# A change to a kernel

A Trainium2 kernel in raw Bass. Each change is traced through the code before it is run; then its result is given, and at the end why.

## The inputs

From the reference program:

~~~python
D_MODEL = 1024
BATCH = 1
SEQ = 1024
DEPTH = 2
DEC_BATCH = 8
DEC_SEQ = 16
PAST_LEN = 512
CHUNK = 64
HEAD_DIM = 64
D_MIX = D_MODEL
H_M = 4
GROUP_HEADS = (D_MIX // HEAD_DIM - H_M) // 3
H_A = GROUP_HEADS
H_B = GROUP_HEADS
H_C = GROUP_HEADS
W_A = H_A * HEAD_DIM
W_B = H_B * HEAD_DIM
W_C = H_C * HEAD_DIM
W_M = H_M * HEAD_DIM
ROT_DIM = HEAD_DIM // 4
ROPE_THETA = 500000.0
H_IDX = 4
D_IDX = HEAD_DIM
TOPK_MAX = 256
Q_BLOCK = 128
BAND_CHUNKS = 8
BAND = BAND_CHUNKS * CHUNK
REL_CLIP = 128
N_MEM = 256
EPS = 1e-6
F32 = jnp.float32
IN_SPLITS = (('a_q', W_A), ('a_k', HEAD_DIM), ('a_v', HEAD_DIM), ('a_qi', H_IDX * D_IDX), ('a_ki', D_IDX),
             ('a_wi', H_IDX), ('a_g', W_A),
             ('b_q', W_B), ('b_k', W_B), ('b_v', W_B), ('b_f', H_B), ('b_g', W_B),
             ('c_q', W_C), ('c_k', W_C), ('c_v', W_C), ('c_g', W_C),
             ('m_q', W_M), ('m_g', W_M))
D_IN = sum(size for _, size in IN_SPLITS)
def setup_inputs(seed: int = 0) -> dict:
    key = jax.random.key(seed)
    ks = jax.random.split(key, 24)
    nrm = lambda k, shape, s=1.0: s * jax.random.normal(k, shape, F32)
    c_keep = min(BAND, PAST_LEN)
    return {
        'x_prompt': nrm(ks[0], (BATCH, SEQ, D_MODEL)),
        'x_sample': nrm(ks[1], (DEC_BATCH, DEC_SEQ, D_MODEL)),
        'cache_a_k': nrm(ks[2], (DEPTH, DEC_BATCH, PAST_LEN, HEAD_DIM)),
        'cache_a_v': nrm(ks[3], (DEPTH, DEC_BATCH, PAST_LEN, HEAD_DIM)),
        'cache_a_kidx': nrm(ks[4], (DEPTH, DEC_BATCH, PAST_LEN, D_IDX)),
        'cache_b_k': nrm(ks[5], (DEPTH, DEC_BATCH, PAST_LEN, H_B, HEAD_DIM)),
        'cache_b_v': nrm(ks[6], (DEPTH, DEC_BATCH, PAST_LEN, H_B, HEAD_DIM)),
        'cache_b_logf': jax.nn.log_sigmoid(nrm(ks[7], (DEPTH, DEC_BATCH, PAST_LEN, H_B))),
        'cache_c_k': nrm(ks[8], (DEPTH, DEC_BATCH, c_keep, H_C, HEAD_DIM)),
        'cache_c_v': nrm(ks[9], (DEPTH, DEC_BATCH, c_keep, H_C, HEAD_DIM)),
        'cache_mem_k': nrm(ks[10], (DEPTH, DEC_BATCH, N_MEM, H_M, HEAD_DIM)),
        'cache_mem_v': nrm(ks[11], (DEPTH, DEC_BATCH, N_MEM, H_M, HEAD_DIM)),
        'mem_prompt': nrm(ks[12], (BATCH, N_MEM, D_MODEL)),
        'w_in': nrm(ks[13], (DEPTH, D_MODEL, D_IN), D_MODEL ** -0.5),
        'w_out': nrm(ks[14], (DEPTH, D_MIX, D_MODEL), D_MIX ** -0.5),
        'g_norm': 1.0 + nrm(ks[15], (DEPTH, D_MODEL), 0.01),
        'b_f': nrm(ks[16], (DEPTH, H_B), 0.1),
        'c_bias': nrm(ks[17], (DEPTH, H_C, 2 * REL_CLIP + 1), 0.1),
        'g_mem': 1.0 + nrm(ks[18], (DEPTH, D_MODEL), 0.01),
        'w_mem_kv': nrm(ks[19], (DEPTH, D_MODEL, 2 * W_M), D_MODEL ** -0.5),
        'g_final': 1.0 + nrm(ks[20], (D_MODEL,), 0.01),
    }
def setup_inputs(seed=0):
    import zlib
    import numpy as np
    out = dict(_drawn_inputs(seed))
    spreads = {}
    factors = {'cache_b_logf': 3.803, 'g_norm': 5.109, 'c_bias': 8.0, 'g_mem': 5.677, 'g_final': 5.894}
    for name, (base, spread) in spreads.items():
        noise = np.random.default_rng([zlib.crc32(name.encode()), seed]).standard_normal(out[name].shape)
        drawn = base * np.exp(spread * noise) if base else spread * noise
        out[name] = __import__('jax').numpy.asarray(drawn.astype(out[name].dtype))
    for name, factor in factors.items():
        out[name] = (out[name] * factor).astype(out[name].dtype)
    return out
~~~

## The kernel

This version passes the check below. Parts that the changes do not touch are left out, as marked.

~~~python
from contextlib import ExitStack
import numpy as np
import concourse.bass as bass
from concourse import mybir
F32 = mybir.dt.float32
ALU = mybir.AluOpType
ACT = mybir.ActivationFunctionType
P = 128
D = 1024
KT = D // P
SEQ = 1024
NT = SEQ // P
ST_ = NT
TILES = list(range(NT + 1))
TOK = SEQ + P
DEPTH = 2
NORMS = NT + 1 + 2
R, STEPS = 8, 16
PAIRS = R // 2
PAST = 512
H, HD = 4, 64
W = H * HD
MEM = 256
TOPK_P = min(256, SEQ // 4)
TOPK_S = min(256, (PAST + STEPS) // 4)
ROT = 8
EPS = 1e-6
NEG = -1.0e30
TAKEN = -3.0e38
SKEYS = PAST + P
CHUNKS = ["A1", "mm", "B1", "B2", "C1", "C2", "M1", "A2", "O0", "O1"]
BRANCHES = "BCMA"
UNITS = {"B": ["B1", "B2"], "C": ["C1", "C2"], "M": ["M1"], "A": ["A2"]}
RING = 5
AHEAD = 2
PHASES = ["B", "C", "MA"]
LAG = 2
SPARE_UNIT = {"B1": 7.0, "C1": 7.0, "A2": 5.6}
SPARE_OTHER = 5.8
SPARE_ITEM = [0.05, 1.0]
GCOL = {"A": 0, "B": W, "C": 2 * W, "M": 3 * W}
XL = 767
C_ID, C_TRI, C_CM, C_FULL, C_CAUS, C_SELT, C_SEL, C_PM, C_HM, C_ROPE = np.cumsum(
    [0, 128, 128, 256, 224, 224, 128, 32, 4, 4]).tolist()
NCONST = C_ROPE + 9 * 16
SEL_TILES = [t for t in range(NT) if (t + 1) * P > TOPK_P]
SC_OFF = {t: sum(u + 1 for u in SEL_TILES if u < t) * P for t in SEL_TILES + [ST_]}
FILL = -TOPK_S % 8
SC_W = SC_OFF[ST_] + SKEYS + FILL
def chunk_tiles(c):
    return [0, 1] if c == "mm" else TILES
def key_tiles(br, t):
    return {"A": range(t + 1), "B": range(t + 1), "C": range(max(0, t - 4), t + 1), "M": range(2)}[br]
def attention_items(br, t):
    j = t - (NT - PAIRS if br == "A" else 0)
    return [(br, h, t) for h in range(H)] + ([(br, j, f"s{j}")] if 0 <= j < PAIRS else [])
def is_sample(item):
    return isinstance(item[2], str)
def blocks(item):
    if is_sample(item):
        return 2 if item[0] == "M" else 5
    return len(key_tiles(item[0], item[2]))
def topk_rounds():
    out = []
    pairs = list(zip(SEL_TILES[0::2], SEL_TILES[1::2]))
    for pair in pairs[:2] + [(ST_,)] + pairs[2:]:
        n = (TOPK_S + FILL if pair == (ST_,) else TOPK_P) // 8
        out += [tuple((t, i, i == n - 1) for t in pair) for i in range(n)]
    return out
def layer_order():
# ... lines 71 to 77 left out
    def select(time):
        spare[0] += time
        while rounds and spare[0] > 0:
            x = rounds.pop(0)
            o.append(("K", x))
            spare[0] -= sum(cost(t) for t, _, _ in x)
# ... lines 84 to 104 left out
    def turn_last():
        if unit[0]:
            c, t = unit[0]
            o.append(("TR", c, t))
            if t == ST_ and c in ("C1", "M1"):
                o.append(("Q", (c[0], 0, "s0")))
            unit[0] = None
    def project(c, t):
        if o[-1][0] != "P" and since[0] < len(pushed):
            turn_last()
        since[0] = len(pushed)
        select(SPARE_UNIT.get(c, SPARE_OTHER))
        o.append(("P", c, t))
        turn_last()
        unit[0] = (c, t)
# ... lines 120 to 137 left out
    queue = []
    def attend(keep):
        while len(queue) > keep:
            push(queue.pop(0))
    for phase in PHASES:
        chunks = [c for br in phase for c in UNITS[br]]
        for t in [ST_] + TILES[:NT]:
# ... lines 145 to 155 left out
                if t == ST_:
                    attend(len(queue) // 2 if n == 0 else 0)
                else:
                    attend(LAG if n else (len(queue) + LAG) // 2)
            new = [attention_items(br, t) for br in phase] if t < NT else []
            while any(new):
                queue += [x.pop(0) for x in new if x]
    turn_last()
    others = [("OT", t, g) for t in TILES for g in range(2)]
    while queue or pushed[-4:] != [None] * 4:
        push(queue.pop(0) if queue else None)
        if others[0][1] < NT - 1:
            o.append(others.pop(0))
# ... lines 169 to 175 left out
    def __init__(self, sem, events, worth=lambda e: 1, credit=0):
        self.sem, self.credit, self.upto = sem, credit, {}
        n = 0
        for e in events:
            assert e not in self.upto, e
            n += worth(e)
            self.upto[e] = n
        self.layer = n
        self.list = list(events)
    def at(self, event):
        return self.credit + self.upto[event]
    def before(self, n):
        return self.credit + (self.upto[self.list[n - 1]] if n else 0)
class Units:
    def __init__(self, sem, name, aps, uses):
        n = len(aps)
        self.aps, self.slot = aps, {u: i % n for i, u in enumerate(uses)}
        self.filled = [Signal(sem(f"{name}{k}_filled"), uses[k::n]) for k in range(n)]
        self.emptied = [Signal(sem(f"{name}{k}_emptied"), uses[k::n], credit=1) for k in range(n)]
        self.index = {u: i // n for i, u in enumerate(uses)}
    def ap(self, use):
        return self.aps[self.slot[use]]
    def fill(self, use):
        return self.filled[self.slot[use]]
    def empty(self, use):
        return self.emptied[self.slot[use]]
    def free(self, use):
        return self.empty(use).before(self.index[use])
def encoder(nc, d):
    order = layer_order()
    items = [s[1] for s in order if s[0] == "S"]
    with ExitStack() as ctx:
        def sb(name, *shape):
            return ctx.enter_context(nc.sbuf_tensor(name, [P] + list(shape), F32))
        def sem(name):
            return ctx.enter_context(nc.semaphore(name))
        hT = sb("hT", KT, TOK)
        wring = sb("wring", 2, KT * 512)
        qT = sb("qT", H, TOK)
        kA = sb("kA", 2, TOK)
        kv = sb("kv", H * TOK)
        kT = kv[:, 0:2 * TOK].rearrange("p (g c) -> p g c", g=2)
        vX = kv[:, 2 * TOK:].rearrange("p (t c) -> p t c", c=W)
        gain = kv[:, 0:D]
        qTA = kv[:, :].rearrange("p (h c) -> p h c", h=H)
        vA = sb("vA", 9, HD)
        gate = sb("gate", 9, W)
        bias = sb("bias", H * 5 * P + SKEYS)
        gateA = bias[:, 0:(NT + 1) * W].rearrange("p (t c) -> p t c", c=W)
        gains = bias[:, 0:2 * D].rearrange("p (n c) -> p n c", n=2)
        halves = bias[:, 0:2 * D].rearrange("p (h c) -> p h c", h=H)
# ... lines 227 to 236 left out
        con = sb("con", NCONST + 1)
        qs = sb("qs", 2, P)
        qsA = qs[:, 0, :]
# ... lines 240 to 252 left out
        psS = ctx.enter_context(nc.psum_tensor("psS", [P, 2, 1024], F32))
        psT = ctx.enter_context(nc.psum_tensor("psT", [P, 2, 512], F32))
        psX = ctx.enter_context(nc.psum_tensor("psX", [P, 2, 512], F32))
        ident = con[:, C_ID:C_ID + P]
# ... lines 257 to 279 left out
        S = Units(sem, "scores", [psS[:, k, :] for k in range(2)], s_uses)
        T = Units(sem, "turned", [psT[:, k, :] for k in range(2)], t_uses)
        X = Units(sem, "acc", [psX[:, k, :] for k in range(2)], x_uses)
# ... lines 283 to 301 left out
        v_stored = Signal(sem("v_stored"), [u for u in [("mm", 0), ("mm", 1)] + v_units], lambda e: 16)
# ... lines 303 to 326 left out
        cdmas = lambda u: 2 if u[1] == "k" and (u[0][0] == "is" or u[0][1][0] == "A") else 1
        cache_loaded = [Signal(sem(f"cache{k}_loaded"), [u for u in cache_loads if cslot[u] == k],
                               lambda u: 16 * cdmas(u)) for k in range(RING)]
        early = lambda x: x[2] < NT // 2
        b_items = [x for x in items if x[0] == "B" and not is_sample(x) and not early(x)]
        last_early = [x for x in items if x[0] == "B" and not is_sample(x) and early(x)][-1]
        zeroed = Signal(sem("queries_zeroed"), ["A"])
        halves_loaded = Signal(sem("bias_halves_loaded"), ["B"], lambda e: 16)
        pbias = [Signal(sem(f"prompt_bias{k}_loaded"), b_items[k::2], lambda e: 16) for k in range(2)]
        strips_loaded = Signal(sem("strips_loaded"), ["C"], lambda e: 16)
        sbias_loads = [("B", j) for j in range(PAIRS)] + [("C", 0)]
        sbias = Signal(sem("sample_bias_loaded"), sbias_loads, lambda e: 32)
        tmask = Signal(sem("token_mask_loaded"), ["m"], lambda e: 16)
# ... lines 340 to 360 left out
        last_prompt = {br: (br, H - 1, NT - 1) for br in BRANCHES}
        last_sample = {br: (br, PAIRS - 1, f"s{PAIRS - 1}") for br in BRANCHES}
        before = {"B": None, "C": "B", "M": "C"}
        def wait(eng, signal, event):
            eng.wait_ge(signal.sem, signal.at(event))
        def rows(ap, l, per_layer, first, n):
            return ap[bass.ds(l * per_layer + first, n), :]
        scratch = gate[:, 0:4, :].rearrange("p a b -> p (a b)")
        def queries(br):
            return qTA if br == "A" else qT
        def gates(br):
            return gateA if br == "A" else gate
        def buf(n):
            return work[:, n % 2, :]
        def turned_buf(n):
            return work[:, 2 + n % 2, :]
        n_item = {x: n for n, x in enumerate(items)}
        def next_layer(eng, name):
            eng.drain().then_inc(layer_over, 1)
            eng.wait_ge(go[name], 1)
            eng.sem_clear(go[name])
        block = ctx.enter_context(nc.Block())
        @block.sync
        def _(sp):
# ... lines 385 to 388 left out
            def load_chunk(l, c):
                n = CHUNKS.index(c)
                if n >= 2:
                    last = [s for s in order if s[0] == "P" and s[1] == CHUNKS[n - 2]][-1]
                    wait(sp, X.fill(last), last)
                sp.dma_start(wring[:, n % 2, :], rows(d["w"], l, len(CHUNKS) * P, n * P, P)
                             ).then_inc(w_loaded[n % 2].sem, 16)
# ... lines 396 to 437 left out
                def cache_upto(l, n):
                    while nxt[0] < n:
                        load_cache(l, cache_loads[nxt[0]])
                        nxt[0] += 1
# ... lines 442 to 480 left out
        def _(pe):
            pe.wait_ge(s_const, 16)
            pe.wait_ge(s_zero, 1)
            def turn(out, src):
                return pe.transpose(out, src, ident)
            with pe.Fori(0, DEPTH) as l:
                for s in order:
                    k = s[0]
                    if k == "turn":
                        n = s[1]
                        wait(pe, normed, n)
                        pe.wait_ge(S.empty(s).sem, S.free(s))
                        if n >= 2:
                            wait(pe, h_act, n - 2)
# ... lines 495 to 497 left out
                    elif k == "P":
# ... lines 499 to 504 left out
                        if c == "O0":
                            wait(pe, merged, ("OA", t))
                        pe.wait_ge(X.empty(s).sem, X.free(s))
                        w = 456 if c == "A1" else 512
                        wv = wring[:, n % 2, :].rearrange("p (k c) -> p k c", k=KT)
# ... lines 510 to 516 left out
                    elif k == "TR" and s in T.slot:
                        c, t = s[1:]
                        wait(pe, worked if c in ("A1", "A2") else staged, (c, t))
                        pe.wait_ge(T.empty(s).sem, T.free(s))
                        src = stage[:, slot_of[(c, t)], :]
                        nb = {"A1": 3, "B1": 4, "C1": 4}.get(c, 2)
                        for b in range(nb):
                            mm = turn(T.ap(s)[:, b * P:(b + 1) * P], src[:, b * P:(b + 1) * P])
                        mm.then_inc(T.fill(s).sem, 1)
                    elif k == "ip":
                        _, t, h = s
                        wait(pe, turned, ("A1", 8))
                        pe.wait_ge(S.empty(s).sem, S.free(s))
                        L = (t + 1) * P
                        for c0 in range(0, L, 512):
                            mm = pe.matmul(S.ap(s)[:, c0:min(L, c0 + 512)], qT[:, h, t * P:(t + 1) * P],
                                           kA[:, 0, c0:min(L, c0 + 512)], start=True, stop=True)
                        mm.then_inc(S.fill(s).sem, 1)
                    elif k == "wrow":
                        wait(pe, wmask_ready, "w")
                        pe.wait_ge(X.empty(s).sem, X.free(s))
                        pe.matmul(X.ap(s)[:, 0:16], con[:, C_SELT:C_SELT + P], wmask[:, :], start=True, stop=True
                                  ).then_inc(X.fill(s).sem, 1)
                    elif k == "is":
                        j = s[1]
                        wait(pe, qs_ready, s)
                        wait(pe, cache_loaded[cslot[(s, "k", None)]], (s, "k", None))
                        pe.wait_ge(S.empty(s).sem, S.free(s))
                        kc = cache[:, cslot[(s, "k", None)], :]
                        for r in range(2):
# ... lines 547 to 550 left out
                    elif k == "iw":
                        j = s[1]
                        wait(pe, relued, ("is", j))
                        wait(pe, scored, ("wrow",))
                        pe.wait_ge(S.empty(s).sem, S.free(s))
                        r = buf(n_work[("is", j)])
                        o = S.ap(s)[32 * j:32 * j + 32, :]
                        pe.matmul(o[:, 0:PAST], wsel[:, j, :], r[:, 0:PAST], start=True, stop=True)
                        pe.matmul(o[:, PAST:SKEYS], wsel[:, j, :], r[:, PAST:SKEYS], start=True, stop=True
                                  ).then_inc(S.fill(s).sem, 1)
                    elif k == "S":
                        br, h, t = s[1]
                        o = S.ap(s)
                        wait(pe, turned, ({"A": "A2", "M": "M1"}.get(br, br + "1"), ST_ if is_sample(s[1]) else t))
                        pe.wait_ge(S.empty(s).sem, S.free(s))
                        if is_sample(s[1]):
                            wait(pe, qs_ready, s)
# ... lines 568 to 592 left out
                                        pe.matmul(o[:, n:SKEYS], qs[:, g, :], kT[:, g, SEQ:TOK], start=(g == 0), stop=False)
                                    base = C_CAUS if br == "B" else C_FULL
                                    mm = pe.matmul(o[:, n:SKEYS], ident, con[:, base + 96 - 32 * j:base + 96 - 32 * j + P],
                                                   start=False, stop=True)
                            mm.then_inc(S.fill(s).sem, 1)
                        else:
                            kb = key_tiles(br, t)
                            keys = {"A": kA[:, 1, :], "B": kT[:, h // 2, :], "C": kT[:, h // 2, :], "M": mK[:, h // 2, :]}[br]
                            k0, L = kb[0] * P, len(kb) * P
                            q = queries(br)[:, h, t * P:(t + 1) * P]
                            plain = L - P if br == "B" else L
                            for c0 in range(0, plain, 512):
                                c1 = min(plain, c0 + 512)
                                mm = pe.matmul(o[:, c0:c1], q, keys[:, k0 + c0:k0 + c1], start=True, stop=True)
                            if br == "B":
                                pe.matmul(o[:, plain:L], q, keys[:, k0 + plain:k0 + L], start=True, stop=False)
                                mm = pe.matmul(o[:, plain:L], ident, con[:, C_TRI:C_TRI + P], start=False, stop=True)
                            mm.then_inc(S.fill(s).sem, 1)
                    elif k == "T":
                        wait(pe, probs, s[1])
                        p = buf(n_item[s[1]])
                        nb = blocks(s[1])
                        for g in range((nb + 3) // 4):
                            u = (s, g)
                            pe.wait_ge(T.empty(u).sem, T.free(u))
                            for b in range(4 * g, min(nb, 4 * g + 4)):
                                mm = turn(T.ap(u)[:, (b - 4 * g) * P:(b - 4 * g + 1) * P], p[:, b * P:(b + 1) * P])
                            mm.then_inc(T.fill(u).sem, 1)
                    elif k == "V":
# ... lines 622 to 624 left out
                        wait(pe, pt_act, s[1])
                        pe.wait_ge(X.empty(s).sem, X.free(s))
                        if br in "BC":
                            wait(pe, staged, (br + "2", ST_ if is_sample(s[1]) else t))
                        o = X.ap(s)
                        if is_sample(s[1]):
# ... lines 631 to 652 left out
                    elif k == "R":
                        j = s[1][1]
                        wait(pe, om_ready, s[1])
                        pe.wait_ge(X.empty(s).sem, X.free(s))
                        pe.matmul(X.ap(s)[32 * j:32 * j + 32, 0:W], con[:, C_SEL:C_SEL + 32],
                                  turned_buf(n_item[s[1]])[:, 0:W], start=True, stop=True).then_inc(X.fill(s).sem, 1)
                    elif k == "OT":
                        g = s[2]
                        wait(pe, o_loaded[g], s)
                        pe.wait_ge(T.empty(s).sem, T.free(s))
                        for b in range(3):
                            mm = turn(T.ap(s)[:, b * P:(b + 1) * P], stage[:, g, b * P:(b + 1) * P])
                        mm.then_inc(T.fill(s).sem, 1)
                    elif k == "OA":
                        t = s[1]
                        wait(pe, gated, last_sample["A"] if t == ST_ else ("A", H - 1, t))
                        pe.wait_ge(T.empty(s).sem, T.free(s))
                        for b in range(2):
                            mm = turn(T.ap(s)[:, b * P:(b + 1) * P], gateA[:, t, b * P:(b + 1) * P])
# ... lines 672 to 674 left out
        def _(act):
            def root(t, sem_, count):
                nc.scalar.activation(scratch, xs[:, t, :], ACT.Square, accum_out=final[:, 0, t:t + 1]).then_inc(sem_, 1)
                act.wait_ge(sem_, count)
                return nc.scalar.activation(final[:, 1, t:t + 1], final[:, 0, t:t + 1], ACT.Sqrt,
                                            scale=1.0 / D, bias=con[:, NCONST:NCONST + 1])
# ... lines 681 to 685 left out
            with act.Fori(0, DEPTH) as l:
                for s in order:
                    k = s[0]
                    if k == "norm" and s[1] >= AHEAD:
# ... lines 690 to 692 left out
                        else:
                            wait(act, mem_loaded[n - NT - 1], n)
                        src = xs[:, n, :] if n <= ST_ else work[:, n % 4, :]
                        nc.scalar.activation(scratch, src, ACT.Square, accum_out=rstd[:, 0, n:n + 1]
# ... lines 697 to 716 left out
                    elif k == "P" and s[1][0] != "O":
# ... lines 718 to 740 left out
                        else:
# ... lines 742 to 744 left out
                            elif c == "A2":
                                wait(act, logits, last_prompt["C"])
                            elif t == ST_:
                                wait(act, X.fill(("P", "mm", 1)), ("P", "mm", 1))
                                act.wait_ge(v_stored.sem, v_stored.at(("mm", 1)))
                            if c == "C2" and t in (ST_, 0):
                                use = ("V", (last_sample if t == ST_ else last_prompt)["B"])
                                wait(act, X.fill(use), use)
                                wait(act, v_stored, ("B2", NT - 1))
                            if c in ("B2", "C2"):
                                nc.scalar.copy(vX[:, t, :], x[:, 0:W])
                            else:
                                nc.scalar.copy(sg[:, 0:W], x[:, 0:W])
                            nc.scalar.activation(sg[:, W:2 * W], x[:, W:2 * W], ACT.Tanh, scale=0.5)
                            nc.scalar.mul(gates(c[0])[:, t, :], x[:, W:2 * W], 0.5).then_inc(X.empty(s).sem, 1)
                        act.drain().then_inc(staged.sem, 1)
                    elif k == "TR" and s in T.slot:
                        c, t = s[1:]
                        wait(act, T.fill(s), s)
                        if c == "A2" and t == ST_:
                            wait(act, zeroed, "A")
                        if c in ("B1", "C1", "M1") and t in (ST_, 0):
                            prev = before[c[0]]
                            use = ("is", PAIRS - 1) if not prev else ("S", (last_sample if t == ST_ else last_prompt)[prev])
                            wait(act, S.fill(use), use)
                            if t == ST_:
                                wait(act, qs_ready, use)
                        tp = T.ap(s)
                        cols = slice(t * P, (t + 1) * P)
                        if c == "mm":
                            nc.scalar.copy(mK[:, :, cols], tp[:, 0:W].rearrange("p (g c) -> p g c", g=2)
                                           ).then_inc(T.empty(s).sem, 1)
                        else:
                            for hp in range(2):
                                half = slice(64 * hp, 64 * hp + 64)
                                last = nc.scalar.mul(queries("A" if c == "A2" else "B")[half, hp:H:2, cols],
                                                     tp[half, 0:W].rearrange("p (g c) -> p g c", g=2), HD ** -0.5)
                            if c in ("B1", "C1"):
                                last = nc.scalar.copy(kT[:, :, cols], tp[:, W:2 * W].rearrange("p (g c) -> p g c", g=2))
                            if c == "A1":
                                for src in range(2):
                                    for dst in range(2):
                                        last = nc.scalar.copy(kA[64 * dst:64 * dst + 64, src, cols],
                                                              tp[64 * src:64 * src + 64, W:W + P])
                            last.then_inc(T.empty(s).sem, 1)
                        act.drain().then_inc(turned.sem, 1)
                    elif k == "F":
# ... lines 792 to 795 left out
                    elif k in ("ip", "is"):
                        n = n_work[s]
                        L = (s[1] + 1) * P if k == "ip" else SKEYS
# ... lines 799 to 809 left out
                    elif k == "S":
                        x_ = s[1]
                        L = blocks(x_) * P
# ... lines 813 to 845 left out
                        act.drain().then_inc(merged.sem, 1)
                next_layer(act, "scalar")
            root(ST_, s_summed, AHEAD + 1).then_inc(s_last, 1)
        @block.vector
        def _(dve):
            v = nc.vector
            v.memset(qT[:, :, :], 0.0)
            v.memset(qs[:, :, :], 0.0)
            v.memset(credit[:, :], 0.0).then_inc(s_zero, 1)
            dve.wait_ge(s_zero, 1)
            dve.wait_ge(s_const, 16)
            def rotate(sg, heads, t):
                a = sg[:, 0:heads * HD].rearrange("p (h d) -> p h d", h=heads)
                x1, x2 = a[:, :, 0:ROT], a[:, :, ROT:2 * ROT]
# ... lines 860 to 871 left out
            with dve.Fori(0, DEPTH) as l:
# ... lines 873 to 875 left out
                for s in order:
                    k = s[0]
                    if k == "norm":
# ... lines 879 to 892 left out
                        v.scalar_tensor_tensor(out=work[:, n % 4, :], in0=src, scalar=rstd[:, 2, n:n + 1],
                                               in1=gain if n <= ST_ else gains[:, 1, :], op0=ALU.mult, op1=ALU.mult).then_inc(normed.sem, 1)
                    elif k == "turn":
                        n = s[1]
# ... lines 897 to 900 left out
                        else:
                            dst = gate[:, :, :].rearrange("p a b -> p (a b)")[:, 4 * MEM:8 * MEM].rearrange(
                                "p (k c) -> p k c", k=4)[:, :, (n - 9) * P:(n - 8) * P]
                        v.tensor_copy(dst, src).then_inc(S.empty(s).sem, 1)
                        dve.drain().then_inc(h_dve.sem, 1)
                    elif k == "P" and (s[1], s[2]) in worked.upto:
# ... lines 907 to 940 left out
                    elif k == "ip":
                        _, t, h = s
                        L = (t + 1) * P
# ... lines 944 to 991 left out
                    elif k == "K":
                        rows_ = []
                        for t, i, end in s[1]:
                            L = SKEYS + FILL if t == ST_ else (t + 1) * P
# ... lines 996 to 1006 left out
                    elif k == "S":
# ... lines 1008 to 1010 left out
                        L = blocks(x_) * P
# ... lines 1012 to 1065 left out
                    elif k == "V":
# ... lines 1067 to 1074 left out
                        if is_sample(x_):
# ... lines 1076 to 1078 left out
                            v.scalar_tensor_tensor(out=turned_buf(n)[:, 0:W].rearrange("p (h d) -> p h d", h=H), in0=o, scalar=ri,
                                                   in1=con[:, C_HM:C_HM + 4].unsqueeze(2).to_broadcast([P, H, HD]),
                                                   op0=ALU.mult, op1=ALU.mult).then_inc(X.empty(s).sem, 1)
                            dve.drain().then_inc(om_ready.sem, 1)
                        else:
# ... lines 1084 to 1087 left out
                    elif k == "R":
# ... lines 1089 to 1091 left out
                        ga = gates(s[1][0])[r0, ST_, :]
                        v.tensor_tensor(ga, X.ap(s)[r0, 0:W], ga, ALU.mult).then_inc(X.empty(s).sem, 1)
                        dve.drain().then_inc(gated.sem, 1)
                next_layer(dve, "vector")
            v.reciprocal(final[:, 0, 0:NT], final[:, 1, 0:NT])
            dve.drain()
            for t in TILES:
# ... lines 1099 to 1102 left out
                v.scalar_tensor_tensor(out=xs[:, t, :], in0=xs[:, t, :], scalar=final[:, 0, t:t + 1],
                                       in1=gain, op0=ALU.mult, op1=ALU.mult).then_inc(fin_done, 1)
        @block.gpsimd
        def _(pool):
# ... lines 1107 to 1110 left out
            pool.wait_ge(s_const, 16)
            def store(dst, src, sem_, **kw):
                pool.dma_start(dst, src, **kw).then_inc(sem_, 16)
            with pool.Fori(0, DEPTH) as l:
                def out_rows(name, t):
                    if t == ST_:
                        return rows(d["s" + name], l, P, 0, P)
                    return rows(d["p" + name], l, SEQ, t * P, P)
# ... lines 1119 to 1130 left out
                            pool.dma_start(d["xr"][h * P:(h + 1) * P, :], d["xl"][h:h + 1, :].to_broadcast([P, XL])
                                           ).then_inc(lines_sem, 16)
                def prompt_bias(m):
                    _, h, t = b_items[m]
                    L = (t + 1) * P
                    pool.dma_start(gains[:, m % 2, 0:L], d["fp"][h:h + 1, 0:L].to_broadcast([P, L])).then_inc(pbias[m % 2].sem, 16)
                def sample_bias(br, j):
                    for r in range(2):
                        if br == "B":
                            src = bass.AP(d["fs"].tensor, (2 * j + r) * SKEYS, [[R * SKEYS, H], [0, STEPS], [1, SKEYS]])
                        else:
                            src = bass.AP(d["xr"].tensor, P - 1, [[P * XL, H], [XL - 1, STEPS], [1, PAST + STEPS]])
                        pool.dma_start(sbias_[64 * r:64 * r + 64, 0:src.shape[-1]], src).then_inc(sbias.sem, 16)
                for s in order:
                    k = s[0]
                    if k == "P" and s[1][0] != "O":
                        c, t = s[1:]
                        sg = stage[:, slot_of[(c, t)], :]
                        done = stored[slot_of[(c, t)]].sem
                        if (c, t) == ("A2", ST_):
                            use = ("V", last_prompt["C"])
                            wait(pool, X.fill(use), use)
                            wait(pool, v_stored, ("C2", NT - 1))
                            pool.drain()
                            g.memset(qTA[64:128, 0:H:2, :], 0.0)
                            pool.drain()
                            g.memset(qTA[0:64, 1:H:2, :], 0.0)
                            pool.drain().then_inc(zeroed.sem, 1)
                        if (c, t) == ("B2", ST_):
                            wait(pool, normed, NORMS - 1)
                            wait(pool, f_dma, "out")
                            src = bass.AP(d["fp"].tensor, 0, [[0, P], [SEQ, H], [1, SEQ // 2]])
                            pool.dma_start(halves, src).then_inc(halves_loaded.sem, 16)
                            sample_bias("B", 0)
# ... lines 1165 to 1168 left out
                        elif c == "A1":
# ... lines 1170 to 1175 left out
                            if t == ST_:
                                for j in range(PAIRS):
                                    last = g.tensor_scalar(wmask[:, 4 * j:4 * j + 4], wi[:, ST_, :], con[:, C_PM + j:C_PM + j + 1],
                                                           None, ALU.mult)
                                last.then_inc(wmask_ready.sem, 1)
                        elif c in ("B1", "C1"):
                            if c == "B1" or t >= 4:
# ... lines 1183 to 1218 left out
                    elif k == "Q" and s[1] in range(PAIRS):
                        j = s[1]
                        if j == 0:
                            wait(pool, turned, ("A1", 8))
                        else:
                            wait(pool, S.fill(("is", j - 1)), ("is", j - 1))
                        last = g.tensor_copy(qsA[:, :].rearrange("p (r h i) -> p r h i", r=2, h=H),
                                             qT[:, :, SEQ + 32 * j:SEQ + 32 * j + 32].rearrange("p h (r i) -> p r h i", r=2))
                        last.then_inc(qs_ready.sem, 1)
                    elif k == "Q":
                        x_ = s[1]
                        br, j, t = x_
                        if j == 0:
                            wait(pool, turned, ({"A": "A2", "M": "M1"}.get(br, br + "1"), ST_))
                        prs = [y for y in items[:n_item[x_]] if is_sample(y)]
                        if prs:
                            wait(pool, S.fill(("S", prs[-1])), ("S", prs[-1]))
                        src = queries(br)[:, :, SEQ + 32 * j:SEQ + 32 * j + 32].rearrange("p h (r i) -> p r h i", r=2)
                        if br == "A":
                            if j == 0:
                                wait(pool, S.fill(("is", PAIRS - 1)), ("is", PAIRS - 1))
                            g.tensor_scalar(selj[:, :], con[:, C_SELT:C_SELT + P], con[:, C_PM + j:C_PM + j + 1], None,
                                            ALU.mult).then_inc(selj_ready.sem, 1)
                            last = g.tensor_copy(qsA[:, :].rearrange("p (r h i) -> p r h i", r=2, h=H), src)
                        else:
                            if br == "B" and j == 0:
                                wait(pool, S.fill(("is", PAIRS - 1)), ("is", PAIRS - 1))
                                g.memset(qs[:, :, :], 0.0)
                                pool.drain()
                            for gg in range(2):
                                dst = qs[:, gg, :].rearrange("p (r h i) -> p r h i", r=2, h=H)[:, :, 2 * gg:2 * gg + 2, :]
                                last = g.tensor_copy(dst, src[:, :, 2 * gg:2 * gg + 2, :])
                        last.then_inc(qs_ready.sem, 1)
                    elif k == "S":
                        x_ = s[1]
                        br, h, t = x_
                        if br == "B" and (is_sample(x_) or x_ == last_early or not early(x_)):
                            wait(pool, logits, x_)
# ... lines 1257 to 1281 left out
def constants():
    con = np.zeros((P, NCONST + 1), np.float32)
# ... lines 1284 to 1292 left out
            w[p[ok], 96 + STEPS * r[ok] + step] = 0
        con[:, base:base + 224] = w
    con[:, C_SELT:C_SELT + P] = (p[:, None] % 32 == (STEPS * r + i)[None, :])
    con[:, C_SEL:C_SEL + 32] = ((STEPS * r + i)[:, None] == np.arange(32)[None, :])
    con[:, C_PM:C_PM + 4] = (p[:, None] // 32 == np.arange(4)[None, :])
    con[:, C_HM:C_HM + 4] = (h[:, None] == np.arange(4)[None, :])
    inv = np.float32(500000.0) ** (-np.arange(ROT, dtype=np.float32) / np.float32(ROT))
    for t in TILES:
        pos = (t * P + p if t < NT else PAST + p % STEPS).astype(np.float32)
        ang = (pos[:, None] * inv[None, :].astype(np.float32)).astype(np.float32)
        con[:, C_ROPE + 16 * t:C_ROPE + 16 * t + 8] = np.cos(ang.astype(np.float64))
        con[:, C_ROPE + 16 * t + 8:C_ROPE + 16 * t + 16] = np.sin(ang.astype(np.float64))
    con[:, NCONST] = EPS
# ... lines 1306 to 1311 left out
    off, cols = 0, {}
# ... lines 1313 to 1315 left out
        cols[name] = w_in[:, :, off:off + n]
# ... lines 1317 to 1330 left out
    con, tmask = constants()
# ... lines 1332 to 1344 left out
_OUTS = {"y": (TOK, D), "pa_k": (DEPTH * SEQ, HD), "pa_v": (DEPTH * SEQ, HD), "pa_ki": (DEPTH * SEQ, HD),
# ... lines 1346 to 1350 left out
_SCRATCH = {"xres": (TOK, D), "oscr": (TOK, 3 * W), "lfnat": (TOK, H), "fp": (H, SEQ), "fs": (H * R, SKEYS), "xl": (H, XL),
            "xr": (H * P, XL)}
def kernel(**inputs):
# ... lines 1354 to 1357 left out
    d = {n: nc.dram_tensor(f"in_{n}", a.shape, F32, kind="ExternalInput").ap() for n, a in arrays.items()}
    d |= {n: nc.dram_tensor(f"out_{n}", s, F32, kind="ExternalOutput").ap() for n, s in _OUTS.items()}
    d |= {n: nc.dram_tensor(f"scratch_{n}", s, F32, kind="Internal").ap() for n, s in _SCRATCH.items()}
# ... lines 1361 to 1370 left out
~~~

## The check

Each version is built for the chip and then run in the instruction-level simulator with its race detector on. The run must end, and the outputs must be finite and agree with the reference within bounds. A version can fail by a data race, a semaphore race, a deadlock, NaN or inf, wrong values, a read of memory that it has not written, or a refusal by the build. The simulator fills memory that was never written with NaN and refuses most reads of bytes that still belong to an earlier tile. The race detector takes semaphore waits and drains, with what follows from them, as order. Queue order serves between TensorE's matmuls and transposes, except in the row-tile case below; on another engine it does not order a compute instruction's write after an earlier compute instruction's read, whatever the distance. It also counts as data races, when nothing orders them, two engines on one PSUM bank and 32-partition quadrant, reads included; two matmuls from different row tiles of one tiling mode into one bank and quadrant; and two Pool instructions in which different Q7 cores both read or both write the same 16 partitions, the cores being counted from each operand's start partition. A wait on an engine's compute instruction covers its earlier compute instructions. Most reads of SBUF or PSUM bytes last written under another tensor's name are refused, padding included.

## Change 1, to the kernel above

~~~diff
--- before.py
+++ after.py
@@ -40,8 +40,8 @@
 SPARE_ITEM = [0.05, 1.0]
 GCOL = {"A": 0, "B": W, "C": 2 * W, "M": 3 * W}
 XL = 767
-C_ID, C_TRI, C_CM, C_FULL, C_CAUS, C_SELT, C_SEL, C_PM, C_HM, C_ROPE = np.cumsum(
-    [0, 128, 128, 256, 224, 224, 128, 32, 4, 4]).tolist()
+C_ID, C_TRI, C_CM, C_FULL, C_CAUS, C_SELT, C_SEL, C_PM, C_HM, C_HALF, C_ROPE = np.cumsum(
+    [0, 128, 128, 256, 224, 224, 128, 32, 4, 4, 2]).tolist()
 NCONST = C_ROPE + 9 * 16
 SEL_TILES = [t for t in range(NT) if (t + 1) * P > TOPK_P]
 SC_OFF = {t: sum(u + 1 for u in SEL_TILES if u < t) * P for t in SEL_TILES + [ST_]}
@@ -211,13 +211,13 @@
             return ctx.enter_context(nc.semaphore(name))
         hT = sb("hT", KT, TOK)
         wring = sb("wring", 2, KT * 512)
-        qT = sb("qT", H, TOK)
+        qT = sb("qT", 2, TOK)
         kA = sb("kA", 2, TOK)
         kv = sb("kv", H * TOK)
         kT = kv[:, 0:2 * TOK].rearrange("p (g c) -> p g c", g=2)
         vX = kv[:, 2 * TOK:].rearrange("p (t c) -> p t c", c=W)
         gain = kv[:, 0:D]
-        qTA = kv[:, :].rearrange("p (h c) -> p h c", h=H)
+        qTA = kv[:, 0:2 * TOK].rearrange("p (g c) -> p g c", g=2)
         vA = sb("vA", 9, HD)
         gate = sb("gate", 9, W)
         bias = sb("bias", H * 5 * P + SKEYS)
@@ -330,7 +330,6 @@
         early = lambda x: x[2] < NT // 2
         b_items = [x for x in items if x[0] == "B" and not is_sample(x) and not early(x)]
         last_early = [x for x in items if x[0] == "B" and not is_sample(x) and early(x)][-1]
-        zeroed = Signal(sem("queries_zeroed"), ["A"])
         halves_loaded = Signal(sem("bias_halves_loaded"), ["B"], lambda e: 16)
         pbias = [Signal(sem(f"prompt_bias{k}_loaded"), b_items[k::2], lambda e: 16) for k in range(2)]
         strips_loaded = Signal(sem("strips_loaded"), ["C"], lambda e: 16)
@@ -523,15 +522,21 @@
                         for b in range(nb):
                             mm = turn(T.ap(s)[:, b * P:(b + 1) * P], src[:, b * P:(b + 1) * P])
                         mm.then_inc(T.fill(s).sem, 1)
-                    elif k == "ip":
+                    elif k == "ip" and s[2] % 2 == 0:
                         _, t, h = s
+                        both = [s, (k, t, h + 1)]
                         wait(pe, turned, ("A1", 8))
-                        pe.wait_ge(S.empty(s).sem, S.free(s))
+                        for u in both:
+                            pe.wait_ge(S.empty(u).sem, S.free(u))
                         L = (t + 1) * P
                         for c0 in range(0, L, 512):
-                            mm = pe.matmul(S.ap(s)[:, c0:min(L, c0 + 512)], qT[:, h, t * P:(t + 1) * P],
-                                           kA[:, 0, c0:min(L, c0 + 512)], start=True, stop=True)
-                        mm.then_inc(S.fill(s).sem, 1)
+                            c1 = min(L, c0 + 512)
+                            for hp, u in enumerate(both):
+                                half = slice(64 * hp, 64 * hp + 64)
+                                mm = pe.matmul(S.ap(u)[:, c0:c1], qT[half, h // 2, t * P:(t + 1) * P],
+                                               kA[half, 0, c0:c1], start=True, stop=True)
+                                if c1 == L:
+                                    mm.then_inc(S.fill(u).sem, 1)
                     elif k == "wrow":
                         wait(pe, wmask_ready, "w")
                         pe.wait_ge(X.empty(s).sem, X.free(s))
@@ -558,7 +563,7 @@
                         pe.matmul(o[:, 0:PAST], wsel[:, j, :], r[:, 0:PAST], start=True, stop=True)
                         pe.matmul(o[:, PAST:SKEYS], wsel[:, j, :], r[:, PAST:SKEYS], start=True, stop=True
                                   ).then_inc(S.fill(s).sem, 1)
-                    elif k == "S":
+                    elif k == "S" and (is_sample(s[1]) or s[1][1] % 2 == 0):
                         br, h, t = s[1]
                         o = S.ap(s)
                         wait(pe, turned, ({"A": "A2", "M": "M1"}.get(br, br + "1"), ST_ if is_sample(s[1]) else t))
@@ -596,18 +601,29 @@
                                                    start=False, stop=True)
                             mm.then_inc(S.fill(s).sem, 1)
                         else:
+                            both = [s, (k, (br, h + 1, t))]
+                            pe.wait_ge(S.empty(both[1]).sem, S.free(both[1]))
                             kb = key_tiles(br, t)
                             keys = {"A": kA[:, 1, :], "B": kT[:, h // 2, :], "C": kT[:, h // 2, :], "M": mK[:, h // 2, :]}[br]
                             k0, L = kb[0] * P, len(kb) * P
-                            q = queries(br)[:, h, t * P:(t + 1) * P]
+                            q = queries(br)[:, h // 2, t * P:(t + 1) * P]
                             plain = L - P if br == "B" else L
                             for c0 in range(0, plain, 512):
                                 c1 = min(plain, c0 + 512)
-                                mm = pe.matmul(o[:, c0:c1], q, keys[:, k0 + c0:k0 + c1], start=True, stop=True)
+                                for hp, u in enumerate(both):
+                                    half = slice(64 * hp, 64 * hp + 64)
+                                    mm = pe.matmul(S.ap(u)[:, c0:c1], q[half, :], keys[half, k0 + c0:k0 + c1],
+                                                   start=True, stop=True)
+                                    if br != "B" and c1 == L:
+                                        mm.then_inc(S.fill(u).sem, 1)
                             if br == "B":
-                                pe.matmul(o[:, plain:L], q, keys[:, k0 + plain:k0 + L], start=True, stop=False)
-                                mm = pe.matmul(o[:, plain:L], ident, con[:, C_TRI:C_TRI + P], start=False, stop=True)
-                            mm.then_inc(S.fill(s).sem, 1)
+                                for hp, u in enumerate(both):
+                                    half = slice(64 * hp, 64 * hp + 64)
+                                    pe.matmul(S.ap(u)[:, plain:L], q[half, :], keys[half, k0 + plain:k0 + L],
+                                              start=True, stop=False)
+                                for u in both:
+                                    pe.matmul(S.ap(u)[:, plain:L], ident, con[:, C_TRI:C_TRI + P], start=False, stop=True
+                                              ).then_inc(S.fill(u).sem, 1)
                     elif k == "T":
                         wait(pe, probs, s[1])
                         p = buf(n_item[s[1]])
@@ -761,8 +777,6 @@
                     elif k == "TR" and s in T.slot:
                         c, t = s[1:]
                         wait(act, T.fill(s), s)
-                        if c == "A2" and t == ST_:
-                            wait(act, zeroed, "A")
                         if c in ("B1", "C1", "M1") and t in (ST_, 0):
                             prev = before[c[0]]
                             use = ("is", PAIRS - 1) if not prev else ("S", (last_sample if t == ST_ else last_prompt)[prev])
@@ -775,10 +789,8 @@
                             nc.scalar.copy(mK[:, :, cols], tp[:, 0:W].rearrange("p (g c) -> p g c", g=2)
                                            ).then_inc(T.empty(s).sem, 1)
                         else:
-                            for hp in range(2):
-                                half = slice(64 * hp, 64 * hp + 64)
-                                last = nc.scalar.mul(queries("A" if c == "A2" else "B")[half, hp:H:2, cols],
-                                                     tp[half, 0:W].rearrange("p (g c) -> p g c", g=2), HD ** -0.5)
+                            last = nc.scalar.mul(queries("A" if c == "A2" else "B")[:, :, cols],
+                                                 tp[:, 0:W].rearrange("p (g c) -> p g c", g=2), HD ** -0.5)
                             if c in ("B1", "C1"):
                                 last = nc.scalar.copy(kT[:, :, cols], tp[:, W:2 * W].rearrange("p (g c) -> p g c", g=2))
                             if c == "A1":
@@ -849,7 +861,6 @@
         @block.vector
         def _(dve):
             v = nc.vector
-            v.memset(qT[:, :, :], 0.0)
             v.memset(qs[:, :, :], 0.0)
             v.memset(credit[:, :], 0.0).then_inc(s_zero, 1)
             dve.wait_ge(s_zero, 1)
@@ -1134,6 +1145,11 @@
                     _, h, t = b_items[m]
                     L = (t + 1) * P
                     pool.dma_start(gains[:, m % 2, 0:L], d["fp"][h:h + 1, 0:L].to_broadcast([P, L])).then_inc(pbias[m % 2].sem, 16)
+                def own_halves(q, j, hp, heads, gg=0):
+                    dst = qs[:, gg, :].rearrange("p (r h i) -> p h r i", r=2, h=H)[:, heads.start + hp:heads.stop:2]
+                    src = q[:, heads.start // 2:heads.stop // 2, SEQ + 32 * j:SEQ + 32 * j + 32]
+                    return g.tensor_scalar(dst, src.rearrange("p g (r i) -> p g r i", r=2),
+                                           con[:, C_HALF + hp:C_HALF + hp + 1], None, ALU.mult)
                 def sample_bias(br, j):
                     for r in range(2):
                         if br == "B":
@@ -1147,15 +1163,6 @@
                         c, t = s[1:]
                         sg = stage[:, slot_of[(c, t)], :]
                         done = stored[slot_of[(c, t)]].sem
-                        if (c, t) == ("A2", ST_):
-                            use = ("V", last_prompt["C"])
-                            wait(pool, X.fill(use), use)
-                            wait(pool, v_stored, ("C2", NT - 1))
-                            pool.drain()
-                            g.memset(qTA[64:128, 0:H:2, :], 0.0)
-                            pool.drain()
-                            g.memset(qTA[0:64, 1:H:2, :], 0.0)
-                            pool.drain().then_inc(zeroed.sem, 1)
                         if (c, t) == ("B2", ST_):
                             wait(pool, normed, NORMS - 1)
                             wait(pool, f_dma, "out")
@@ -1222,8 +1229,8 @@
                             wait(pool, turned, ("A1", 8))
                         else:
                             wait(pool, S.fill(("is", j - 1)), ("is", j - 1))
-                        last = g.tensor_copy(qsA[:, :].rearrange("p (r h i) -> p r h i", r=2, h=H),
-                                             qT[:, :, SEQ + 32 * j:SEQ + 32 * j + 32].rearrange("p h (r i) -> p r h i", r=2))
+                        for hp in range(2):
+                            last = own_halves(qT, j, hp, slice(0, H))
                         last.then_inc(qs_ready.sem, 1)
                     elif k == "Q":
                         x_ = s[1]
@@ -1233,21 +1240,21 @@
                         prs = [y for y in items[:n_item[x_]] if is_sample(y)]
                         if prs:
                             wait(pool, S.fill(("S", prs[-1])), ("S", prs[-1]))
-                        src = queries(br)[:, :, SEQ + 32 * j:SEQ + 32 * j + 32].rearrange("p h (r i) -> p r h i", r=2)
                         if br == "A":
                             if j == 0:
                                 wait(pool, S.fill(("is", PAIRS - 1)), ("is", PAIRS - 1))
                             g.tensor_scalar(selj[:, :], con[:, C_SELT:C_SELT + P], con[:, C_PM + j:C_PM + j + 1], None,
                                             ALU.mult).then_inc(selj_ready.sem, 1)
-                            last = g.tensor_copy(qsA[:, :].rearrange("p (r h i) -> p r h i", r=2, h=H), src)
+                            for hp in range(2):
+                                last = own_halves(qTA, j, hp, slice(0, H))
                         else:
                             if br == "B" and j == 0:
                                 wait(pool, S.fill(("is", PAIRS - 1)), ("is", PAIRS - 1))
                                 g.memset(qs[:, :, :], 0.0)
                                 pool.drain()
                             for gg in range(2):
-                                dst = qs[:, gg, :].rearrange("p (r h i) -> p r h i", r=2, h=H)[:, :, 2 * gg:2 * gg + 2, :]
-                                last = g.tensor_copy(dst, src[:, :, 2 * gg:2 * gg + 2, :])
+                                for hp in range(2):
+                                    last = own_halves(qT, j, hp, slice(2 * gg, 2 * gg + 2), gg)
                         last.then_inc(qs_ready.sem, 1)
                     elif k == "S":
                         x_ = s[1]
@@ -1296,6 +1303,7 @@
     con[:, C_SEL:C_SEL + 32] = ((STEPS * r + i)[:, None] == np.arange(32)[None, :])
     con[:, C_PM:C_PM + 4] = (p[:, None] // 32 == np.arange(4)[None, :])
     con[:, C_HM:C_HM + 4] = (h[:, None] == np.arange(4)[None, :])
+    con[:, C_HALF:C_HALF + 2] = (p[:, None] // 64 == np.arange(2)[None, :])
     inv = np.float32(500000.0) ** (-np.arange(ROT, dtype=np.float32) / np.float32(ROT))
     for t in TILES:
         pos = (t * P + p if t < NT else PAST + p % STEPS).astype(np.float32)
~~~

### Trace

1. The hunks, in order.
   - Constants: C_HALF is inserted with width 2, and C_ROPE and NCONST move up by 2.
   - `qT` shrinks to [P, 2, TOK]. `qTA` becomes `kv[:, 0:2 * TOK]`, the same bytes as `kT`.
   - The semaphore `queries_zeroed` is removed.
   - PE "ip": one step for each even h fills two S uses, with 64-row operands.
   - PE "S": prompt items run only at even h, and each fills its own use and that of h+1.
   - ACT "TR": the `zeroed` wait goes, and one mul over 128 partitions replaces two.
   - DVE: the memset of `qT` goes.
   - Pool: `own_halves` is added, the A2 memsets and their waits go, and both "Q" arms use `own_halves`.
   - `constants` fills the C_HALF columns.

2. Constants. The widths list now sums to 128+128+256+224+224+128+32+4+4 = 1128 for C_HALF, and C_ROPE = 1130. Ten names precede C_ROPE and the cumsum has eleven entries, so the unpacking matches. `con` is sized from NCONST, and the rope columns are named relative to C_ROPE. Columns 1128 and 1129 hold p//64 == 0 and p//64 == 1. The `con` load is partly in left-out lines, but the Pool block waits for `s_const` before its loop. This place closes.

3. Query layout. Turned stage block g has head 2g in partitions 0-63 and head 2g+1 in 64-127. The new mul writes `[:, :, cols]` from `tp[:, 0:W]` as [128, 2, 128], which agrees with `qT[half, h // 2, ...]`. For ip, `kA[64*dst:..., src, cols]` duplicates the keys in both halves, so `kA[half, 0, ...]` serves hp = 0 and hp = 1. For C and M, `kT[:, h // 2, :]` and `mK[:, h // 2, :]` carry each head's key in its own half. The contraction over 64 rows gives the value that the zeros gave before.

4. Was any zero in `qT` still needed? `own_halves` multiplies by 1 or 0 per partition and writes heads hp, hp+2 on all 128 partitions. For `heads = slice(0, 4)`, hp=0 writes h=0,2 and hp=1 writes h=1,3, so `qsA` is fully written. For gg=1, heads 2 and 3 are written from group 1; the other heads stay zero after `g.memset(qs...)`. The source group `heads.start // 2 : heads.stop // 2` is 0:2, 0:1 or 1:2, matching counts 2, 1, 1. The sources are finite, having been written by TR at ST_. The removed DVE memset is therefore not missed.

5. The removed A2 block held waits on `X.fill(("V", last_prompt["C"]))` and `v_stored ("C2", NT-1)`; the act wait on `zeroed` is removed too. Do qTA writes now race? The V wait protected vX at `kv[:, 2*TOK:]`, which qTA no longer covers. The bytes covered now are kT's, last read by S of C. ACT at "P" A2 has `wait(act, logits, last_prompt["C"])`, and logits of that item follow its S matmul; its PE-side predecessors, the C samples included, are covered too. C1's own stores take from `stage`, as far as printed lines show. No race is seen here.

6. Row tiles and banks. Each S slot is 1024 fp32, two 2 KiB banks: slot 0 has banks 0-1 of psS, slot 1 banks 2-3. Row tile 0-63 goes to u=both[0], 64-127 to both[1]. If the slots differ, the two row tiles are never in one bank. L up to 1024 splits at 512, one bank per matmul. The B diagonal block opens with a 64-row start=True matmul and closes with the 128-row ident matmul into the same columns. Per use the fill is incremented once, at c1 == L or at the ident matmul. The pairing thus stands or falls with the slots of s and its partner.

7. Slots: `self.slot = {u: i % n for i, u in enumerate(uses)}` with n = 2. `free(use)` is `empty(use).before(index[use])`: the count reached once the previous use of that same slot is emptied. Are h and h+1 always neighbours in use order? Phase "B": queue B0, B1, B2, B3, then the sample; B0 at slot a, B1 at 1-a. The pair waits for the emptying of the two uses before it, both already filled. Phase "C" is alike. Whether the T steps that free the work buffers stand early enough depends on `push`, which is left out. The ip order is left out also.

8. Phase "MA". `new = [attention_items(br, t) for br in phase]` gives the lists M and A, and `queue += [x.pop(0) for x in new if x]` takes one from each in turn. At t=0 the queue is M0, A0, M1, A1, M2, A2, M3, A3, Ms0. Nothing in the diff alters this order. With M0 at slot a (index i), A0 is at 1-a, M1 at a with index i+1, A1 at 1-a.

9. Hand run for M0 of t=0. `both = [("S", ("M",0,0)), ("S", ("M",1,0))]`. The first wait, on S.free(M0), needs the use before it on slot a emptied, and passes. The new line `pe.wait_ge(S.empty(both[1]).sem, S.free(both[1]))` has S.free(M1) = credit + upto of list[i], which is M0 itself. So PE waits for M0's scores to be emptied. M0's fill increment is attached to matmuls that stand after this wait in the same branch. ACT or DVE cannot empty M0 before it is filled. The count stays one short.

10. Could anything break this? Another S use between M0 and M1 besides A0 would shift parity, making the slots differ. Printed S users are turn, ip, is, iw and S. The memory turns belong to the norm part, and ip/is/iw precede the replacement of `qT` by B queries (`use = ("is", PAIRS - 1)` gates B1's TR). So none falls there in phase MA. A middle trip, t=5, has M0, A0, M1, A1 and so on with the A sample last: again M0 and M1 share a slot. A0 with A1 likewise. The last trip, t=7, is the same. Had the wait not been there, both row tiles would write one bank.

11. Other places after the finding: the Pool `own_halves` instructions run on all 128 partitions from start 0, so each core keeps its own 16 partitions; the operands are SBUF only. SBUF shrinks by 2*TOK*4 bytes per partition, so space is no issue.

12. Weighing: the queries, zeros and qTA aliasing hold. The wait in step 9 is unsatisfiable on every schedule, since PE's own later instruction has to supply it. It rests on `push` issuing S in queue order, partly unseen; any earlier stall in ip or phase B would be the same kind. The forecast is a deadlock, met at the first M pair of layer 0.

Verdict before the run: it deadlocks (chance of passing: 4 in 100).

### Result

The version deadlocked.

~~~text
DeadlockException: Deadlock detected!
simulate(): machine quiescent with 17 timeline(s) still parked — deadlock:
  Core 0: PE waits for ACT, ACT waits for DVE, DVE waits for PE.
  The program has branches, so an instruction said to be still to come may never run.
  Core 0: PE is stuck at I-2896 (Matmult, kernel.py:615): scores1_emptied (Sem118) is 58 and must be >= 59. ACT I-4714 (Activation, kernel.py:820) adds 1 on each pass of its loop, and ACT is stuck in that loop at I-5770; 93 more instructions would add to it.
  Core 0: ACT is stuck at I-5770 (EventSemaphore, just before kernel.py:830): logits_ready (Sem164) is 72 and must be >= 73. DVE I-7004 (Drain, just before kernel.py:1060) adds 1 on each pass of its loop, and DVE is stuck in that loop at I-8357; 143 more instructions would add to it.
  Core 0: DVE is stuck at I-8357 (EventSemaphore, just b
~~~

## Trying a fix

Step 9. PE's `scores1_emptied` is 58 and needs 59, the emptying of M0, which PE itself has yet to fill; `logits_ready` 72 is the 36 B plus 36 C items. The repair tried here queues h and h+1 as neighbours, since alternate slots come from adjacent uses.

~~~diff
--- before.py
+++ after.py
@@ -160,5 +160,5 @@
             new = [attention_items(br, t) for br in phase] if t < NT else []
             while any(new):
-                queue += [x.pop(0) for x in new if x]
+                queue += [x.pop(0) for x in new for _ in x[:2]]
     turn_last()
     others = [("OT", t, g) for t in TILES for g in range(2)]
~~~

Each tile now queues M0 M1 A0 A1 M2 M3 A2 A3, then the one sample, so every pair is adjacent and takes both slots. Phases B and C keep their order, and their 72 items ran. No A item moves earlier, so its selection rounds should still precede it. The risks are left-out ring or `push` lines tied to alternating M and A, and the removed `v_stored` wait. Both look smaller than the cured fault. Chance of passing: 82 in 100.

The patched version passed the check.

The pass confirms that neighbouring partners clear the M and A pairs and that the paired "ip", B and C arms hold as printed; the patched version was not run on a chip. The patch cures the fault and adds no wait. It gives up only the one-by-one alternation of M and A items: they now alternate in pairs. The forecast's risks from left-out ring and `push` lines did not show.

## Why change 1 failed

The deciding rule comes from the code: a wait may not need an increment that only later work on its own queue can bring about. In the original kernel each head waited for its own slot and was filled before the next head's wait, so the interleaving was harmless. A chip would hang too (not run): the Trainium skill's page on debugging hangs names unsatisfiable semaphore waits as a cause.

The trace in hindsight. The forecast was right. Step 9 decided it, on the order and slots of step 8; both hold.

The result settles the doubt left in steps 7 and 12: in the first layer the ip pairs and phases B and C ran through before the stall at the first item of "MA". It also bears out that no other scores use shifted the parity between M0 and M1, for which step 10 relied partly on a layer order that is left out. The patched version changes only that item order and passes, so the queries, zeros and aliasing of steps 3 to 5 held in this check as well.

To carry over. When one step is made to acquire both of two rotating slots for a pair of uses, list the uses in issue order for every phase, interleaved ones included, and check that the partners are neighbours on different slots; otherwise the second acquisition waits for the release of the first use, or of a use between the partners, which this step or a later one on the same queue has yet to fill.
